# A change to a kernel

A Trainium2 kernel in Tile for eight cores. Each change is traced through the code before it is run; then its result is given, and at the end why.

## The inputs

From the reference program:

~~~python
D_MODEL = 1024
BATCH = 1
SEQ = 512
DEPTH = 1
HEAD_DIM = 64
N_MOBA_HEADS = 6
N_SB_HEADS = 6
N_MEM_HEADS = 4
MOBA_WIDTH = N_MOBA_HEADS * HEAD_DIM
SB_WIDTH = N_SB_HEADS * HEAD_DIM
MEM_WIDTH = N_MEM_HEADS * HEAD_DIM
N_MEM = 256
MOBA_BLOCK = 256
MOBA_TOPK = 3
MOBA_QCHUNK = 64
SB_QBLOCK = 128
N_BUCKETS = 32
MAX_DISTANCE = 128
N_GROUPS = 4
EXPERTS_PER_GROUP = 8
N_EXPERTS = N_GROUPS * EXPERTS_PER_GROUP
EXPERT_TOPK = 2
D_EXPERT = 512
MOE_BLOCK = 256
N_BRANCH = 3
PROJ_WIDTH = 3 * MOBA_WIDTH + 3 * SB_WIDTH + MEM_WIDTH + N_BRANCH * D_MODEL
DEEPNORM_ALPHA = (2.0 * DEPTH) ** 0.25
DEEPNORM_BETA = (8.0 * DEPTH) ** -0.25
LN_EPS = 1e-5
NEG = -1e30
kernel_name = "hybrid_moba_stickbreak_memxattn_hiermoe_deepnorm"
_drawn_inputs = setup_float32
def setup_float32(seed: int = 0) -> dict:
    key = jax.random.key(0)
    ks = jax.random.split(key, 20)
    f32 = jnp.float32
    L, D = DEPTH, D_MODEL
    def nrm(k, shape, scale):
        return jax.random.normal(k, shape, f32) * scale
    return {
        "x": nrm(ks[0], (BATCH, SEQ, D), 1.0),
        "mem": nrm(ks[1], (BATCH, N_MEM, D), 1.0),
        "w_in": nrm(ks[2], (L, D, PROJ_WIDTH), D ** -0.5),
        "w_mem_kv": nrm(ks[3], (L, D, 2 * MEM_WIDTH), D ** -0.5),
        "rel_bias": nrm(ks[4], (N_BUCKETS, N_MOBA_HEADS), 0.5),
        "w_br_moba": nrm(ks[5], (L, MOBA_WIDTH, D), MOBA_WIDTH ** -0.5),
        "w_br_sb": nrm(ks[6], (L, SB_WIDTH, D), SB_WIDTH ** -0.5),
        "w_br_mem": nrm(ks[7], (L, MEM_WIDTH, D), MEM_WIDTH ** -0.5),
        "w_out": nrm(ks[8], (L, D, D), D ** -0.5 * DEEPNORM_BETA),
        "ln1_g": 1.0 + nrm(ks[9], (L, D), 0.02),
        "ln1_b": nrm(ks[10], (L, D), 0.02),
        "w_router_group": nrm(ks[11], (L, D, N_GROUPS), D ** -0.5),
        "b_router_group": nrm(ks[12], (L, N_GROUPS), 0.01),
        "w_router_expert": nrm(ks[13], (L, D, N_EXPERTS), D ** -0.5),
        "b_router_expert": nrm(ks[14], (L, N_EXPERTS), 0.01),
        "w_gate": nrm(ks[15], (L, N_EXPERTS, D, D_EXPERT), D ** -0.5),
        "w_up": nrm(ks[16], (L, N_EXPERTS, D, D_EXPERT), D ** -0.5),
        "w_down": nrm(ks[17], (L, N_EXPERTS, D_EXPERT, D), D_EXPERT ** -0.5 * DEEPNORM_BETA),
        "ln2_g": 1.0 + nrm(ks[18], (L, D), 0.02),
        "ln2_b": nrm(ks[19], (L, D), 0.02),
    }
def setup_float32(seed=0):
    import zlib
    import numpy as np
    out = dict(_drawn_inputs(seed))
    spreads = {}
    factors = {'b_router_group': 7.592, 'b_router_expert': 7.561, 'ln2_g': 2.913, 'ln2_b': 2.842}
    for name, (base, spread) in spreads.items():
        noise = np.random.default_rng([zlib.crc32(name.encode()), seed]).standard_normal(out[name].shape)
        drawn = base * np.exp(spread * noise) if base else spread * noise
        out[name] = __import__('jax').numpy.asarray(drawn.astype(out[name].dtype))
    for name, factor in factors.items():
        out[name] = (out[name] * factor).astype(out[name].dtype)
    return out
def setup_inputs():
    return {k: jnp.asarray(v).astype(jnp.bfloat16) for k, v in setup_float32(0).items()}
~~~

## The kernel

This version passes the check below. Parts that the changes do not touch are left out, as marked.

~~~python
import math
from contextlib import ExitStack
import numpy as np
import ml_dtypes
from concourse import mybir
import concourse.bass as bass
from concourse.libnrt import PhysicalAddress, get_dma_mask_from_physical, logical_to_physical_core_id
ds = bass.ds
BF = mybir.dt.bfloat16
F32 = mybir.dt.float32
U32 = mybir.dt.uint32
ALU = mybir.AluOpType
ACT = mybir.ActivationFunctionType
AX = mybir.AxisListType
ALPHA = 2.0 ** 0.25
EPS = 1e-5
NEG = -1e30
C = 64
GROUPS = [list(range(8))]
def input_shard_spec():
    ax = ("core_a", "core_b", "hbm")
    return {
        "w_gate": (None, ax, None, None),
        "w_up": (None, ax, None, None),
        "w_down": (None, ax, None, None),
    }
def _bucket(rel):
    rel = np.maximum(rel, 0)
    relf = np.maximum(rel, 1).astype(np.float32)
    large = 16 + (np.log(relf / np.float32(16)) / np.float32(math.log(8.0)) * np.float32(16)).astype(np.int32)
    return np.where(rel < 16, rel, np.minimum(large, 31))
def _onehot():
    m = np.arange(384)
    rel = m - 127
    oh = np.zeros((33, 384))
    oh[_bucket(rel), m] = (rel >= 0).astype(np.float32)
    oh[31, :] -= 1.0
    oh[32, :] = rel < 0
    return oh.astype(ml_dtypes.bfloat16)
def kernel(tc, ins, outs):
    nc = tc.nc
    oh_d = nc.inline_tensor(_onehot(), name="const_oh")
    with tc.sbuf_pool(name="wt", bufs=1) as wp, tc.psum_pool(name="ps", bufs=7) as pp, \
# ... lines 44 to 47 left out
        def ps(name):
            return pp.tile([128, 512], F32, name=name, tag="ps")
        def psb(name):
            return pp.tile([128, 1024], BF, name=name, tag="ps")
        def after(ins, earlier):
            tc.add_manual_dep(ins.ins, earlier.ins.name,
                              mybir.DependencyInfo(mybir.DependencyClass.NoSync, mybir.DependencyReason.DATA), reason="order")
        def table(name, earlier):
            after(nc.scalar.preload_act_table_set(name), earlier)
# ... lines 57 to 62 left out
        dum = wp.tile([128, 512], BF, name="dum")
        nc.vector.memset(dum[:], 0.0)
        wps = wpp.tile([128, 512], F32, name="wps")
        def keep_busy(n, w=512, after=None):
            for _ in range(n):
                m = tc.keep_in_program_order(nc.tensor.matmul(wps[:, 0:w], dum[:, 0:128], dum[:, 0:w], start=True, stop=True))
                if after is not None:
                    tc.add_manual_dep(m.ins, after.ins.name,
                                      mybir.DependencyInfo(mybir.DependencyClass.Sync, mybir.DependencyReason.DATA), reason="paced")
                    after = None
        keep_busy(6)
        ca = wp.tile([128, 4, 128], BF, name="ca")
        cg = wp.tile([128, 2, 128], BF, name="cg")
        nc.gpsimd.memset(cg[:, 0, :], 1.0)
        IDN, ANT, NT, NEGM = (ca[:, i, :] for i in range(4))
        ONE, NO = cg[:, 0, :], cg[:, 1, :]
        cb = wp.tile([128, 224], BF, name="cb")
        US = cb[:, 0:128]
        IOT = cb[:, 128:192]
        IO32 = cb[0:64, 128:160]
        COLG = cb[0:64, 192:224]
        selh = wp.tile([2, 128], BF, name="selh")
        SELH = selh[:]
        def select(out, src, step, base, cm, op, fill=0.0):
            nc.gpsimd.affine_select(out=out, in_=src, pattern=[[step, 128]], compare_op=op, fill=fill, base=base, channel_multiplier=cm)
        select(IDN, ONE, -1, 0, 1, ALU.is_equal)
        win = ins["w_in"][0]
        wmk = ins["w_mem_kv"][0]
        x = sp.tile([128, 4, 1024], BF, name="x", tag="x")
# ... lines 92 to 94 left out
        W = sp.tile([128, 8, 3, 2, 64], BF, name="W")
        WM = sp.tile([128, 8, 4, 64], BF, name="WM")
        rb = wp.tile([33, 1], BF, name="rb")
        nc.vector.memset(rb[32:33, :], NEG)
        oh = wp.tile([33, 384], BF, name="oh")
        BAND = wp.tile([128, 240], BF, name="band")
        PAIR = wp.tile([128, 128], F32, name="pair")
        IDF = wp.tile([128, 128], F32, name="idf")
        lnr = wp.tile([2, 4, 512], BF, name="lnr")
        WRe = wp.tile([128, 2, 4, 32], BF, name="WRe")
        WRg = wp.tile([128, 2, 4, 4], BF, name="WRg")
        gb = wp.tile([128, 2, 2, 4], BF, name="gb")
        BRb = wp.tile([1, 40], BF, name="BRb")
        nc.gpsimd.memset(BRb[:], NEG)
        EPSC = wp.tile([128, 1], F32, name="epsc")[:]
        nc.gpsimd.memset(EPSC, EPS / ALPHA ** 2)
        small = []
        for i, nm in enumerate(("ln1_g", "ln1_b", "ln2_g", "ln2_b")):
# ... lines 113 to 118 left out
        def few(n):
            for _ in range(min(n, len(small))):
                o, i = small.pop(0)
                nc.sync.dma_start(out=o, in_=i)
        def head_w(t, b):
            o = b * 1152 + t * 384
            nc.sync.dma_start(out=W[:, :, t, b, :],
                              in_=win[:, ds(hab * 64 + o, 64)].rearrange("(k p) c -> p k c", p=128))
# ... lines 127 to 134 left out
        mem = sp.tile([128, 2, 1024], BF, name="mem")
# ... lines 136 to 145 left out
        WG = sp.tile([128, 8, 384], BF, name="WG")
# ... lines 147 to 149 left out
        WBR = sp.tile([128, 8, 512], BF, name="WBR")
        wchain = []
        wq = []
        def wdma(out, in_):
            wq.append((out, in_))
        def release(n, after=None):
            for _ in range(min(n, len(wq))):
# ... lines 157 to 159 left out
                if after is not None:
                    tc.add_manual_dep(d.ins, after.ins.name, dep, reason="weight stream stage")
                    after = None
                if wchain:
                    tc.add_manual_dep(d.ins, wchain[-1].ins.name,
                                      mybir.DependencyInfo(mybir.DependencyClass.NoSync, mybir.DependencyReason.DATA),
                                      reason="weight stream order")
                if len(wchain) >= 4:
                    tc.add_manual_dep(d.ins, wchain[-4].ins.name, dep, reason="weight stream depth")
# ... lines 169 to 173 left out
        WO = sp.tile([128, 4, 1024], BF, name="WO")
        for q in range(4):
            wdma(WO[:, q, :], ins["w_out"][0, ds(hp + q * 128, 128), :])
        EW = []
        def load_expert(pool, e):
            g = pool.tile([128, 8, 512], BF, name=f"wg{e}")
            u = pool.tile([128, 8, 512], BF, name=f"wu{e}")
            d = pool.tile([128, 4, 1024], BF, name=f"wd{e}")
            for t, nm in ((g, "w_gate"), (u, "w_up"), (d, "w_down")):
                v = ins[nm][0, e].rearrange("(k p) f -> p k f", p=128)
                n = v.shape[1] // 2
                if nm == "w_down":
                    for q in range(4):
                        f, h = q % 2, q // 2
                        if e == 3:
                            c = slice(q * 256, q * 256 + 256)
                            wdma(t[:, :, c], v[:, :, c])
                            continue
# ... lines 192 to 204 left out
        for e in range(3):
            load_expert(wp, e)
        left = 14
        while small:
# ... lines 209 to 212 left out
        xT = sp.tile([128, 8, 512], BF, name="xT")
        for j in range(4):
            t = psb("tr")
            for k in range(8):
                nc.tensor.transpose(t[:, k * 128:(k + 1) * 128], x[:, j, k * 128:(k + 1) * 128], IDN)
            tv = t[:].rearrange("p (k t) -> p k t", k=8)
            nc.vector.tensor_copy(xT[:, 0:4, j * 128:(j + 1) * 128], tv[:, 0:4, :])
            nc.scalar.copy(xT[:, 4:8, j * 128:(j + 1) * 128], tv[:, 4:8, :])
        xo = sp.tile([128, 8, 4, 16], BF, name="xo")
        nc.scalar.copy(xo[:], xT[:].rearrange("p k (j t) -> p k j t", j=4)[:, :, :, ds(own, 16)])
        nc.gpsimd.memset(NO, -1.0)
        select(ANT, ONE, 1, -127, 1, ALU.is_equal)
        select(NT, NO, -1, 0, 1, ALU.is_ge)
        nc.gpsimd.memset(NEGM, 0.0)
        select(NEGM, NEGM, 1, 0, -1, ALU.is_gt, NEG)
        select(US, ONE, 1, 0, -1, ALU.is_gt)
        nc.gpsimd.iota(IOT, pattern=[[1, 64]], base=0, channel_multiplier=0, allow_small_or_imprecise_dtypes=True)
        nc.gpsimd.iota(COLG, pattern=[[1, 4], [0, 8]], base=0, channel_multiplier=0, allow_small_or_imprecise_dtypes=True)
        select(SELH, ONE[0:2, :], 1, 0, -64, ALU.is_ge)
        select(SELH, SELH, -1, 63, 64, ALU.is_ge)
        nc.gpsimd.memset(BAND[:], 0.0)
        nc.gpsimd.tensor_copy(IDF[:], IDN)
        br_ps = ps("br_ps")
        nc.tensor.matmul(br_ps[0:1, 0:384], rb[:], oh[:], start=True, stop=True)
        brow = sp.tile([1, 384], BF, name="brow")
        nc.vector.tensor_copy(brow[:], br_ps[0:1, 0:384])
        H = sp.tile([128, 256], BF, name="H")
        bv = brow[:, 0:256]
        nc.scalar.dma_start(out=H[:], in_=bass.AP(bv.tensor, bv.offset, [list(bv.ap[0]), [1, 128], [1, 256]]))
        qT = sp.tile([128, 512], BF, name="qT")
        kTa = sp.tile([128, 512], BF, name="kTa")
        kTb = sp.tile([128, 512], BF, name="kTb")
        V = sp.tile([128, 4, 2, 64], BF, name="V")
        Vm = sp.tile([128, 2, 64], BF, name="Vm")
        qm = sp.tile([128, 512], BF, name="qm")
        km = sp.tile([128, 256], BF, name="km")
        nc.gpsimd.memset(kTa[64:128, :], 0.0)
        nc.gpsimd.memset(kTb[0:64, :], 0.0)
        p = ps("q")
        for k in range(8):
# ... lines 253 to 260 left out
        def vproj(j):
            for k in range(8):
                nc.tensor.matmul(pv[:, j * 128:(j + 1) * 128], xT[:, k, j * 128:(j + 1) * 128],
                                 W[:, k, 2].rearrange("p a c -> p (a c)"), start=(k == 0), stop=(k == 7))
        vproj(0)
        zps = {}
        SPm = sp.tile([128, 4, 512], BF, name="SPm")
        AP = sp.tile([128, 2, 4, 512], BF, name="AP", tag="x")
        AT, Pa = AP[:, 0], AP[:, 1]
        for kc in (3, 2, 1, 0):
            w = 512 - 128 * kc
            z = ps(f"z{kc}")
            nc.tensor.matmul(z[:, 0:w], kTb[:, kc * 128:(kc + 1) * 128], qT[:, kc * 128:512], start=True, stop=False)
            nc.tensor.matmul(z[:, 0:128], IDN, NEGM, start=False, stop=True)
            sp_last = nc.scalar.activation(SPm[:, kc, 0:w], z[:, 0:w], ACT.Softplus)
            zps[kc] = z
# ... lines 277 to 280 left out
        def gate(b):
            p = ps("g")
            for k in range(8):
                nc.tensor.matmul(p[:], WG[:, k, b * 128:(b + 1) * 128], xT[:, k, :], start=(k == 0), stop=(k == 7))
            last = nc.scalar.activation(GT[:, b, :, :].rearrange("p s (j t) -> p j s t", j=4),
                                        p[:].rearrange("p (j s t) -> p j s t", j=4, s=8), ACT.Tanh, scale=0.5)
            return last
        GT = sp.tile([128, 3, 8, 64], BF, name="GT")
        mx = sp.tile([128, 4], F32, name="mx")
        nmx = sp.tile([128, 4], F32, name="nmx")
        rs = sp.tile([128, 4], F32, name="rs")
        def moba_scores(qc):
            w = 128 * (qc + 1)
            s = ps("s")
            nc.tensor.matmul(s[:, 0:w], qT[:, qc * 128:(qc + 1) * 128], kTa[:, 0:w], start=True, stop=False)
            k0 = max(0, qc - 1)
            for kc in range(k0, qc + 1):
                nc.tensor.matmul(s[:, kc * 128:(kc + 1) * 128], H[:, (qc - kc) * 128:(qc - kc + 1) * 128], ANT,
                                 start=False, stop=(kc == qc))
            nc.vector.reduce_max(mx[:, qc:qc + 1], s[:, 0:w], axis=AX.X)
            nc.vector.tensor_scalar(nmx[:, qc:qc + 1], mx[:, qc:qc + 1], -1.0, None, op0=ALU.mult)
            nc.scalar.activation(Pa[:, qc, 0:w], s[:, 0:w], ACT.Exp, bias=nmx[:, qc:qc + 1], accum_out=rs[:, qc:qc + 1])
        def sb_sum(kc):
            w = 512 - 128 * kc
            z = zps[kc]
            for k2 in range(3, kc, -1):
                nc.tensor.matmul(z[:, (k2 - kc) * 128:w], NO, SPm[:, k2, 0:512 - 128 * k2], start=False, stop=False, skip_group_check=True)
            nc.tensor.matmul(z[:, 0:w], NT, SPm[:, kc, 0:w], start=False, stop=True, skip_group_check=True)
            nc.scalar.activation(AT[:, kc, 0:w], z[:, 0:w], ACT.Exp)
        moba_scores(3)
# ... lines 311 to 317 left out
        mT = sp.tile([128, 8, 256], BF, name="mT")
        for j in range(2):
            t = psb("tr")
            for k in range(8):
                nc.tensor.transpose(t[:, k * 128:(k + 1) * 128], mem[:, j, k * 128:(k + 1) * 128], IDN)
            tv = t[:].rearrange("p (k t) -> p k t", k=8)
            nc.vector.tensor_copy(mT[:, :, j * 128:(j + 1) * 128], tv)
        nc.gpsimd.tensor_copy(WM[:, :, 2, :], WM[:, :, 1, :])
        p = ps("qm_ps")
        for k in range(4):
# ... lines 328 to 341 left out
        Yn = sp.tile([128, 4, 192], BF, name="Yn")
# ... lines 343 to 348 left out
        mm = sp.tile([128, 4], F32, name="mm")
        nmm = sp.tile([128, 4], F32, name="nmm")
        ms = sp.tile([128, 4], F32, name="ms")
        Pm = sp.tile([128, 4, 256], BF, name="Pm")
        for h2 in range(2):
            s = ps("sm")
            for q2 in range(2):
                qc = h2 * 2 + q2
                nc.tensor.matmul(s[:, q2 * 256:(q2 + 1) * 256], qm[:, qc * 128:(qc + 1) * 128], km[:], start=True, stop=True)
            nc.vector.reduce_max(mm[:, h2 * 2:h2 * 2 + 2], s[:].rearrange("p (a b) -> p a b", a=2), axis=AX.X)
            nc.vector.tensor_scalar(nmm[:, h2 * 2:h2 * 2 + 2], mm[:, h2 * 2:h2 * 2 + 2], -1.0, None, op0=ALU.mult)
# ... lines 360 to 363 left out
        PTa = sp.tile([128, 4, 512], BF, name="PTa")
        ya = ps("ya")
        t = psb("pt")
        for kc in range(4):
            nc.tensor.transpose(t[:, kc * 128:(kc + 1) * 128], Pa[:, 3, kc * 128:(kc + 1) * 128], IDN)
        for kc in range(3):
            nc.tensor.transpose(t[:, 512 + kc * 128:512 + (kc + 1) * 128], Pa[:, 2, kc * 128:(kc + 1) * 128], IDN)
        nc.scalar.copy(PTa[:, 3, :], t[:, 0:512])
        nc.vector.tensor_copy(PTa[:, 2, 0:384], t[:, 512:896])
        t = psb("pt2")
        for qc in (1, 0):
            for kc in range(qc + 1):
                nc.tensor.transpose(t[:, (2 * qc + kc) * 128:(2 * qc + kc + 1) * 128], Pa[:, qc, kc * 128:(kc + 1) * 128], IDN)
        nc.vector.tensor_copy(PTa[:, 1, 0:256], t[:, 256:512])
        nc.vector.tensor_copy(PTa[:, 0, 0:128], t[:, 0:128])
# ... lines 379 to 383 left out
        ra = sp.tile([128, 4], F32, name="ra")
# ... lines 385 to 387 left out
        PTm = sp.tile([128, 4, 2, 128], BF, name="PTm")
        t = psb("ptm")
        for qc in range(4):
            for kc in range(2):
                nc.tensor.transpose(t[:, (2 * qc + kc) * 128:(2 * qc + kc + 1) * 128], Pm[:, qc, kc * 128:(kc + 1) * 128], IDN)
        nc.vector.tensor_copy(PTm[:].rearrange("p a b c -> p (a b c)"), t[:])
        gate(1)
# ... lines 395 to 399 left out
        rm = sp.tile([128, 4], F32, name="rm")
# ... lines 401 to 405 left out
        Gr = sp.tile([128, 3, 4, 128], BF, name="Gr")
        Yr = sp.tile([128, 3, 8, 64], BF, name="Yr")
        PMs = sp.tile([128, 2, 256], F32, name="PMs")
        PR = sp.tile([128, 2, 256], F32, name="PR")
        def cores(arm):
            base = arm.logical - arm.logical % 8
            return arm.logical % 8, [logical_to_physical_core_id(base + q, arm.node_id_4) for q in range(8)]
        def masks(phys, q):
            m = [get_dma_mask_from_physical(phys[q], d) for d in phys]
            far = min(m, key=lambda v: bin(v).count("1"))
            return [v if v == far else v & ~far or v for v in m]
        def send(cc, arm, phys, sem, pieces, whole=False):
            q = arm.logical % 8
            m = [get_dma_mask_from_physical(phys[q], d) for d in phys] if whole else masks(phys, q)
            groups = {}
            for S, a, b in pieces:
                dst = PhysicalAddress.from_phys(phys[S], node_id=arm.node_id_4)
                groups.setdefault(m[S], []).append(([a], [bass.Dst(b, rid=dst.rid, pnc=dst.pnc, write_sem=sem.sem)]))
            cc.remote_dma_fused([bass.RemoteDMATransfer(dma_engine_mask=k, pieces=v) for k, v in groups.items()])
        def lanes(phys, q, r):
            return bin(masks(phys, q)[r]).count("1")
        mixcc = es_mix.enter_context(tc.collective(replica_groups=GROUPS, shared_outs=[Gr[:], Yr[:], PR[:]], sems=5))
        for arm in tc.SwitchCoreId([mybir.EngineType.Pool], n=128):
            r, phys = cores(arm)
            def send_y(t3, sem):
                send(mixcc, arm, phys, sem, [(S, Yn[T * 16:T * 16 + 16, j, t3 * 64:t3 * 64 + 64],
                                              Yr[w * 64 + j * 16:w * 64 + j * 16 + 16, t3, r, :])
                                             for S in range(8) for w, T in ((0, S ^ 1), (1, S)) for j in range(4)])
            def send_g(b):
                g = 3 * r + b
                send(mixcc, arm, phys, mixcc.sems[2], [(S, GT[:, b, T, :], Gr[:, g // 8, g % 4, w * 64:w * 64 + 64])
                                                       for S in range(g % 8 // 4, 8, 2) for w, T in ((0, S ^ 1), (1, S))])
# ... lines 438 to 446 left out
            mixcc.wait_inc(mixcc.sems[2], sum(lanes(phys, g // 3, r) for g in range(24) if g % 8 // 4 == r % 2), acquire=[Gr[:]])
        pace = tc.keep_in_program_order(nc.tensor.matmul(wps[:], dum[:, 0:128], dum[:], start=True, stop=True))
        release(7, pace)
        table("natural_log_exp_and_others", last_tanh)
        LN = wp.tile([128, 4, 512], BF, name="LN")
        def ln_rows(i, later=None):
            p = ps("lnp")
            nc.tensor.matmul(p[:], SELH, lnr[:, i, :], start=True, stop=True)
            c = nc.scalar.copy(LN[:, i, :], p[:])
            if later is not None:
                after(c, later)
        yT = sp.tile([128, 8, 128], BF, name="yT")
        tp = [psb("ytp0"), psb("ytp1")]
        for i in range(8):
            b = i // 3
            tc.keep_in_program_order(nc.tensor.transpose(
                tp[i // 4][:, i % 4 * 128:i % 4 * 128 + 128],
                Yr[:, b, 2 * (i - 3 * b):2 * (i - 3 * b) + 2, :].rearrange("p a c -> p (a c)"), IDN))
        for i in range(2):
            nc.vector.tensor_scalar(yT[:, 4 * i:4 * i + 4], tp[i][:, 0:512].rearrange("p (i t) -> p i t", i=4), 0.5 / ALPHA, None,
# ... lines 467 to 476 left out
        WRb = sp.tile([128, 8, 40], BF, name="WRb")
        nc.gpsimd.memset(WRb[:], 0.0)
        nc.gpsimd.tensor_copy(WRb[:, :, 0:4], WRg[:].rearrange("p h k c -> p (h k) c"))
        nc.gpsimd.tensor_copy(WRb[:, :, 8:40], WRe[:].rearrange("p h k c -> p (h k) c"))
        WRx = wp.tile([128, 8, 40], F32, name="WRx")
        gcb = sp.tile([128, 2, 8, 64], BF, name="gcb")
        gbv = gb[:].rearrange("p i h k -> p i (h k)")
        nc.gpsimd.tensor_tensor(WRx[:], WRb[:], gbv[:, 0].unsqueeze(2).to_broadcast([128, 8, 40]), op=ALU.mult)
        for i in range(2):
            nc.gpsimd.tensor_copy(gcb[:, i], gbv[:, i].unsqueeze(2).to_broadcast([128, 8, 64]))
        p = ps("s12")
        nc.tensor.matmul(p[0:64, 40:80], ONE[0:1, 0:64], BRb[:], start=True, stop=False)
        for k in range(8):
            nc.tensor.matmul(p[0:64, 40:80], gcb[:, 1, k, :], WRb[:, k, :], start=False, stop=(k == 7))
        for k in range(8):
            nc.tensor.matmul(p[0:64, 0:40], gcb[:, 0, k, :], WRb[:, k, :], start=(k == 0), stop=(k == 7))
        S12 = wp.tile([64, 80], F32, name="S12")
        nc.scalar.copy(S12[:], p[0:64, 0:80])
        mg = sp.tile([128, 2, 4, 64], BF, name="mg")
        tb = sp.tile([128, 3, 2, 4, 64], BF, name="tb")
        Gv = Gr[:].rearrange("p b c (w t) -> p b w c t", w=2)
        def gated(b, w):
            tc.keep_in_program_order(nc.vector.scalar_tensor_tensor(
                tb[:, b, w], Gv[:, b, w], 1.0, brp[b][:, w], op0=ALU.add, op1=ALU.mult))
        def gsum(o, i0, i1):
            tc.keep_in_program_order(nc.vector.tensor_tensor(o, i0, i1, op=ALU.add))
        for w in range(2):
            gated(0, w)
            gated(1, w)
            gsum(tb[:, 0, w], tb[:, 0, w], tb[:, 1, w])
            gated(2, w)
            gsum(mg[:, w], tb[:, 0, w], tb[:, 2, w])
        def half_mix(w, mix, first):
            for c in range(4):
                for q in range(2):
                    for h in range(2):
                        o = h * 512 + q * 256
                        nc.tensor.matmul(mix[q][h * 64:(h + 1) * 64, 0:256], mg[:, w, c, :], WO[:, c, o:o + 256],
                                         start=(first and c == 0), stop=(c == 3), skip_group_check=True)
        mix = [ps("mix0"), ps("mix1")]
        for q in range(2):
            for h in range(2):
                for i in range(2):
                    nc.tensor.matmul(mix[q][h * 64:(h + 1) * 64, i * 128:i * 128 + 128],
                                     xo[:, h * 4 + q * 2 + i].rearrange("p j t -> p (j t)"), IDN, start=(i == 0), stop=False,
                                     skip_group_check=True)
        pm = [ps("pm0"), ps("pm1")]
        half_mix(0, pm, True)
        for q in range(2):
            pmi = nc.scalar.copy(PMs[:, q], pm[q][:, 0:256])
            if q == 0:
                pm0 = pmi
        ln_rows(0, pmi)
        ln_rows(1, pmi)
        half_mix(1, mix, False)
        for arm in tc.SwitchCoreId([mybir.EngineType.Pool], n=128):
            r, phys = cores(arm)
            for q in range(2):
                send(mixcc, arm, phys, mixcc.sems[3 + q], [(r ^ 1, PMs[:, q], PR[:, q])], whole=True)
            for q in range(2):
                mixcc.wait_inc(mixcc.sems[3 + q], bin(get_dma_mask_from_physical(phys[r ^ 1], phys[r])).count("1"), acquire=[PR[:, q]])
        es_mix.close()
        release(7, pm0)
        bsum = wp.tile([128, 16], F32, name="bsum")
        nc.vector.reduce_sum(bsum[:], IDF[:].rearrange("p (b c) -> p c b", b=8), axis=AX.X)
        nc.vector.tensor_copy(BAND[:, 112:128], bsum[:])
        nc.gpsimd.tensor_tensor(PAIR[:, 0:64], IDF[:, 0:64], IDF[:, 64:128], op=ALU.add)
        nc.gpsimd.tensor_scalar(PAIR[:, 64:128], PAIR[:, 0:64], 1.0 / 1024, None, op0=ALU.mult)
        nc.gpsimd.tensor_copy(PAIR[:, 0:64], PAIR[:, 64:128])
        def ln_finish(sps):
            mo = wp.tile([128, 4], F32, name="mo", bufs=2)
            nc.vector.tensor_scalar(mo[:, 2:3], sps[:, 0:1], sps[:, 0:1], sps[:, 1:2], op0=ALU.mult, op1=ALU.subtract)
            tc.keep_in_program_order(nc.scalar.activation(mo[:, 2:3], mo[:, 2:3], ACT.Ln, scale=-1.0, bias=EPSC))
            nc.scalar.activation(mo[:, 3:4], mo[:, 2:3], ACT.Exp, scale=-0.5)
            return mo, sps[:, 0:1]
        mxs = wp.tile([128, 2, 256], F32, name="mxs")
        def ln_pair(m4):
            sps = ps("sps")
            for c in range(2):
                tc.keep_in_program_order(nc.tensor.matmul(sps[:, 0:2], PAIR[:], m4[:, c, :], start=(c == 0), stop=(c == 1)))
            return sps
        m4 = wp.tile([128, 2, 2], F32, name="m4", bufs=2)
        sq = wp.tile([128, 2, 256], F32, name="sq")
        mxf = mxs[:].rearrange("p q d -> p (q d)")
        for q in range(2):
            nc.vector.tensor_tensor_reduce(mxs[:, q], mix[q][:, 0:256], PR[:, q], 1.0, 0.0, op0=ALU.add, op1=ALU.add, accum_out=m4[:, q, 0:1])
            nc.scalar.activation(sq[:, q], mxs[:, q], ACT.Square, accum_out=m4[:, q, 1:2])
        rp = [ps("rp0"), ps("rp1")]
        for k in range(4):
            tc.keep_in_program_order(nc.tensor.transpose(rp[k // 2][:, (k % 2) * 128:(k % 2 + 1) * 128], mxf[:, k:512:4], IDF[:]))
        sps = ln_pair(m4)
        es.close()
        es = ExitStack()
        sp = es.enter_context(tc.sbuf_pool(name="late", bufs=1, reuse_waits="tile"))
        load_expert(sp, 3)
        rT = sp.tile([128, 4, 128], F32, name="rT")
        nc.vector.tensor_copy(rT[:, 0:2, :], rp[0][:, 0:256].rearrange("p (k t) -> p k t", k=2))
        tc.keep_in_program_order(nc.scalar.copy(rT[:, 2:4, :], rp[1][:, 0:256].rearrange("p (k t) -> p k t", k=2)))
        lg = ps("lg")
        for k in range(4):
            for h in range(2):
                nc.tensor.matmul(lg[0:64, 0:40], rT[:, k, h * 64:(h + 1) * 64], WRx[:, h * 4 + k, :],
                                 start=(k == 0 and h == 0), stop=(k == 3 and h == 1))
        x1b = sp.tile([128, 512], BF, name="x1b")
        x1l = sp.tile([128, 512], BF, name="x1l")
        mo, mean = ln_finish(sps)
        xr = sp.tile([128, 512], F32, name="xr")
        x1 = sp.tile([128, 512], F32, name="x1")
        L = sp.tile([64, 40], F32, name="L")
        ed0 = sp.tile([64, 1], F32, name="nr")[:]
        g8 = sp.tile([64, 8], F32, name="g8")
        gi8 = sp.tile([64, 8], U32, name="gi8")
        inorder = tc.keep_in_program_order
        inorder(nc.vector.scalar_tensor_tensor(xr[:], mxf, mean, LN[:, 0, :], op0=ALU.subtract, op1=ALU.mult))
        inorder(nc.vector.tensor_scalar(ed0, mo[0:64, 3:4], -1.0, None, op0=ALU.mult))
        inorder(nc.vector.scalar_tensor_tensor(x1b[:], xr[:], mo[:, 3:4], LN[:, 1, :], op0=ALU.mult, op1=ALU.add))
        inorder(nc.vector.scalar_tensor_tensor(L[:], S12[:, 0:40], mean[0:64], lg[0:64, 0:40], op0=ALU.mult, op1=ALU.subtract))
        inorder(nc.vector.scalar_tensor_tensor(L[:], L[:], ed0, S12[:, 40:80], op0=ALU.mult, op1=ALU.add))
        ev = inorder(nc.vector.max(g8[:], L[:, 0:8]))
        keep_busy(3, after=ev)
        inorder(nc.vector.max_index(gi8[:], g8[:], L[:, 0:8]))
        gf = sp.tile([64, 1], F32, name="gf")
        inorder(nc.vector.tensor_copy(gf[:], gi8[:, 0:1]))
        gd = sp.tile([64, 4], F32, name="gd")
        ge = sp.tile([64, 4], F32, name="ge")
        gs = sp.tile([64, 1], F32, name="gs")
        Lm = sp.tile([64, 32], F32, name="Lm")
# ... lines 604 to 607 left out
        e8 = sp.tile([64, 8], F32, name="e8")
        ei8 = sp.tile([64, 8], U32, name="ei8")
        ev = nc.vector.max(e8[:], Lm[:])
        keep_busy(4, after=ev)
        nc.vector.max_index(ei8[:], e8[:], Lm[:])
        ef = sp.tile([64, 2], F32, name="ef")
        ed = sp.tile([64, 4], F32, name="ed")
        nc.vector.tensor_tensor(ed[:, 0:1], e8[:, 1:2], e8[:, 0:1], op=ALU.subtract)
        last_exp = nc.scalar.activation(ed[:, 1:2], ed[:, 0:1], ACT.Exp)
        H1 = sp.tile([64, 32], F32, name="H1")
        H2 = sp.tile([64, 32], F32, name="H2")
# ... lines 619 to 624 left out
        Gd = sp.tile([64, 32], F32, name="Gd")
# ... lines 626 to 629 left out
        keep_busy(2, after=gdi)
        G4 = sp.tile([128, 4, 4], F32, name="G4")
        Mk = sp.tile([128, 5, 4], BF, name="Mk")
        nc.gpsimd.memset(Mk[:, 4], 0.0)
        thr = sp.tile([1, 512 // C - 1], F32, name="thr")
        for i in range(512 // C - 1):
            nc.gpsimd.memset(thr[:, i:i + 1], float(C * (i + 1)))
        X1r = sp.tile([128, 4, 2, 512], BF, name="X1r")
        with tc.collective(replica_groups=GROUPS, shared_outs=[G4[:], X1r[:]], sems=2) as cc:
            sem, sem2 = cc.sems
            for q in range(2):
                for h in range(2):
                    c = slice(q * 256, q * 256 + 256)
                    cc.remote_dma_broadcast_einops(X1r[:, :, h, c], x1b[h * 64:(h + 1) * 64, c], remote_sem=sem,
                                                   repeat="R (j p) f -> S (R p) j f", sizes={"j": 4})
# ... lines 645 to 650 left out
        ps0 = sp.tile([128, 4, 4], F32, name="ps0")
        nc.vector.tensor_scalar(ps0[:], Mk[:, 0:4], -1e6, 1e6, op0=ALU.mult, op1=ALU.add)
        pos = ps("pos")
        nc.tensor.matmul(pos[:, 0:20], US, Mk[:].rearrange("p j e -> p (j e)"), start=True, stop=False, skip_group_check=True)
        for j in range(4):
            nc.tensor.matmul(pos[:, (j + 1) * 4:20], ONE, Mk[:, j, :].unsqueeze(1).to_broadcast([128, 4 - j, 4]),
                             start=False, stop=(j == 3), skip_group_check=True)
        keep_busy(2)
        keep_busy(1, 256)
        ps4 = sp.tile([128, 4, 4], F32, name="ps4")
        nc.vector.tensor_tensor(ps4[:], ps0[:], pos[:, 0:16].rearrange("p (j e) -> p j e", j=4), op=ALU.add)
        G4b = sp.tile([128, 4, 4], BF, name="G4b")
        nc.vector.tensor_copy(G4b[:], G4[:])
        P = sp.tile([128, 4, 4, C], BF, name="P")
# ... lines 665 to 667 left out
        x1i = nc.vector.scalar_tensor_tensor(x1[:], xr[:], mo[:, 3:4], LN[:, 1, :], op0=ALU.mult, op1=ALU.add)
        nc.gpsimd.tensor_tensor(x1l[:], x1[:], x1b[:], op=ALU.subtract)
        tc.add_manual_dep(x1i.ins, lastP.ins.name, mybir.DependencyInfo(mybir.DependencyClass.NoSync, mybir.DependencyReason.DATA),
                          reason="after dispatch")
        cm = sp.tile([1, 1], F32, name="cm")
        nc.vector.reduce_max(cm[:], pos[0:1, 16:20], axis=AX.X)
        past = sp.tile([1, 512 // C - 1], F32, name="past")
        nc.vector.tensor_scalar(past[:], thr[:], cm[:], None, op0=ALU.is_lt)
        nrf = sp.tile([1, 1], F32, name="nrf")
        nc.vector.reduce_sum(nrf[:], past[:], axis=AX.X)
        nri = sp.tile([1, 1], mybir.dt.int32, name="nri")
        nc.vector.tensor_copy(nri[:], nrf[:])
        XG = sp.tile([128, 2, 8, 128], BF, name="XG")
        PT = sp.tile([128, 3, 4, 128], BF, name="PT")
        gsl = sp.tile([128, 3], F32, name="gsl")
        Ys = sp.tile([128, 2, 1024], BF, name="Ys")
        def dispatch(P):
            for pr in range(2):
# ... lines 686 to 705 left out
                for j in range(4):
                    nc.tensor.transpose(t[:, j * 128:(j + 1) * 128], P[:, j, 2 * pr:2 * pr + 2, :].rearrange("p e c -> p (e c)"), IDN)
                nc.vector.tensor_copy(PT[:, pr], t[:, 0:512].rearrange("p (j t) -> p j t", j=4))
                if pr:
                    for i in range(2):
                        nc.gpsimd.tensor_copy(PT[64 - i * 64:128 - i * 64, 2], PT[i * 64:i * 64 + 64, 1])
        dispatch(P)
        Part = sp.tile([128, 4, 1024], BF, name="Part")
        Rr = sp.tile([128, 4, 1024], BF, name="Rr")
        def gate_up(e, extra=None, pw=None):
            pw = pw or [ps("pg"), ps("pu")]
            paced = e == 3 and extra is None
            for w in range(2):
                p = pw[w]
                for i in range(32):
                    k, f = (i // 4, i % 4) if paced else (i % 8, i // 8)
                    nc.tensor.matmul(p[:, f * 64:f * 64 + 64], EW[e][w][:, k, f * 128:(f + 1) * 128],
                                     XG[:, e // 2, k, (e % 2) * 64:(e % 2) * 64 + 64],
                                     start=(i == 0 if paced else k == 0), stop=(k == 7), skip_group_check=True)
            sg = sp.tile([128, 256], F32, name="sg", bufs=2)
            a = nc.scalar.activation(sg[:], pw[0][:, 0:256], ACT.Silu)
            hh = sp.tile([128, 4, 64], BF, name="hh" if extra is None else "hhx", bufs=4)
            nc.vector.tensor_tensor(hh[:].rearrange("p f c -> p (f c)"), sg[:], pw[1][:, 0:256], op=ALU.mult)
            return hh, a
        pinned = [False]
        def pin(f):
            return (lambda *a, **k: tc.keep_in_program_order(f(*a, **k))) if pinned[0] else f
        def down(pr, hh, py, h):
            for f in range(4):
                for i in range(2):
                    nc.tensor.matmul(py[i * 64:i * 64 + 64, :], hh[i][:, f, :], EW[2 * pr + i][2][:, f, h * 512:(h + 1) * 512],
                                     start=(f == 0), stop=(f == 3), skip_group_check=True)
        def down2(hh, py, h):
            v = EW[2][2][:, :, h * 512:(h + 1) * 512].rearrange("p f (q a c) -> p f q a c", q=2, a=2)
            for f in range(4):
                for i in range(2):
                    nc.tensor.matmul(py[i * 64:i * 64 + 64, 0:256], hh[:, f, :], v[:, f, :, 1 - i, :],
                                     start=(f == 0), stop=(f == 3), skip_group_check=True)
            o = Ys[:, 1, h * 512:(h + 1) * 512].rearrange("p (q a c) -> p q a c", q=2, a=2)
            pv = py[:, 0:256].rearrange("p (q c) -> p q c", q=2)
            nc.scalar.activation(o[0:64, :, 1, :], pv[0:64], ACT.Copy, scale=gsl[0:64, 1:2])
            nc.vector.tensor_scalar(o[64:128, :, 0, :], pv[64:128], gsl[64:128, 1:2], None, op0=ALU.mult)
        def down3(hh, pys, q):
            t = slice(q * 128, q * 128 + 128)
            for f in range(4):
                for i in range(2):
                    pin(nc.tensor.matmul)(pys[i if q == 3 else q % 2][i * 64:i * 64 + 64, t], hh[:, f, :],
                                          EW[3][2][:, f, q * 256 + i * 128:q * 256 + i * 128 + 128],
                                          start=(f == 0), stop=(f == 3), skip_group_check=True)
            o = q * 256
            for i in range(2):
                r = slice(i * 64, i * 64 + 64)
                d = Ys[r, 1, o + i * 128:o + i * 128 + 128]
                b = i if q == 3 else q % 2
# ... lines 760 to 763 left out
        def scale(pr, py, h):
            o = h * 512
            if pr:
                for i in range(2):
                    r = slice(i * 64, i * 64 + 64)
                    nc.scalar.activation(Ys[r, 1, o:o + 512], py[r, :], ACT.Copy, scale=gsl[r, 1 + i:2 + i])
            else:
                nc.scalar.activation(Ys[:, 0, o:o + 512], py[:], ACT.Copy, scale=gsl[:, 0:1])
        def back(pr, j, h, p):
            pin(nc.tensor.matmul)(p[:], PT[:, pr, j, :], Ys[:, pr, h * 512:(h + 1) * 512], start=(pr == 0), stop=(pr == 1),
                             skip_group_check=True)
        def overflow(nr):
            PartX = sp.tile([128, 4, 1024], BF, name="PartX")
            nc.gpsimd.memset(PartX[:], 0.0)
            psr = sp.tile([128, 4, 4], F32, name="psr")
            nc.vector.tensor_copy(psr[:], ps4[:])
            PX = sp.tile([128, 4, 4, C], BF, name="PX")
            with tc.For_i(0, nr):
# ... lines 782 to 786 left out
                for pr in range(2):
                    hx = [gate_up(2 * pr + i, True)[0] for i in range(2)]
                    for h in range(2):
                        py = ps("py")
# ... lines 791 to 800 left out
        def first(again=None):
            hh = [gate_up(e, again)[0] for e in range(3)]
            for h in range(2):
                py = ps("py")
                down(0, hh, py, h)
                scale(0, py, h)
            for h in range(2):
                down2(hh[2], ps("py"), h)
        first()
        y2 = sp.tile([128, 2, 256], BF, name="y2")
        warm = sp.tile([128, 2, 8], BF, name="warm")
        def combine(cc, PartX):
# ... lines 813 to 819 left out
            X0 = sp.tile([128, 2, 512], F32, name="X0", bufs=2)
# ... lines 821 to 823 left out
                    nc.vector.tensor_tensor(X0[:, j], pys[j][:], PartX[:, 2 * j + 1, 512:1024], op=ALU.add)
                elif j:
                    nc.vector.tensor_copy(X0[:, j], pys[j][:])
                else:
                    nc.scalar.copy(X0[:, j], pys[j][:])
            h3, last_silu = gate_up(3, pw=pw)
            table("natural_log_exp_and_others", last_silu)
            a1 = [ps("acc") for j in range(4)]
            acc.append([a1[1], a1[0], a1[2], a1[3]])
            pinned[0] = True
            back(0, 0, 1, acc[1][0])
            def evac(q, j):
                a = acc[q // 2][j][:, q % 2 * 256:q % 2 * 256 + 256]
                c = slice(q * 256, q * 256 + 256)
                if q >= 2 and j % 2:
                    nc.vector.tensor_tensor(Part[:, j, c], a, X0[:, j // 2, q % 2 * 256:q % 2 * 256 + 256], op=ALU.add)
                elif PartX is not None:
                    nc.vector.tensor_tensor(Part[:, j, c], a, PartX[:, j, c], op=ALU.add)
                elif q < 2 and j % 2:
                    nc.vector.tensor_copy(Part[:, j, c], a)
                else:
                    nc.scalar.copy(Part[:, j, c], a)
            esem = [cc.sems[i] for i in (0, 1, 2, 3, 10)]
            def gather(q):
                h, c = q // 2, slice(q % 2 * 256, q % 2 * 256 + 256)
                for j in range(4):
                    for i in range(2):
                        n = q % 2 * 256 + i * 128
                        pin(nc.tensor.matmul)(acc[h][j][:, n:n + 128], PT[:, 2 - i, j, :],
                                              Ys[:, 1, h * 512 + n:h * 512 + n + 128],
                                              start=(q >= 2 and j % 2 == 1), stop=True, skip_group_check=True)
                    evac(q, j)
                    if j % 2:
                        o = slice(q * 256, q * 256 + 256)
                        cc.remote_dma_broadcast_einops(Rr[:, j - 1:j + 1, o], Part[:, j - 1:j + 1, o],
                                                       remote_sem=esem[4 if q == 3 and j == 3 else q],
                                                       rearrange="R (S p) j d -> S (R p) j d")
            down3(h3, pys, 0)
            back(0, 2, 1, acc[1][2])
            down3(h3, pys, 1)
            gather(0)
            down3(h3, pys, 2)
            gather(1)
            down3(h3, pys, 3)
            gather(2)
            gather(3)
            zf = [ps("zf0"), ps("zf1")]
            for c in range(2):
                cs = slice(c * 256, c * 256 + 256)
                for i, xx in enumerate((x1b, x1l)):
                    for r in range(0, 128, 32):
                        pin(nc.tensor.matmul)(zf[c][r:r + 32, 0:256], IDN[:, r:r + 32], xx[:, cs], start=(i == 0), stop=False,
                                              skip_group_check=True, tile_position=(0, r))
            pinned[0] = False
            for q in range(4):
                o = slice(q * 256, q * 256 + 256)
                if q < 3:
                    cc.wait_inc(esem[q], 32, acquire=[Rr[:, :, o]])
                else:
                    cc.wait_inc(esem[3], 16, acquire=[Rr[:, 0:2, o]])
                    cc.wait_inc(esem[4], 16, acquire=[Rr[:, 2:4, o]])
            for h in range(2):
                for c in range(2):
                    for j in range(4):
                        o, r = 112 - j % 2 * 16, h * 64 + j // 2 * 32
                        nc.tensor.matmul(zf[c][r:r + 32, 0:256], BAND[:, o:o + 32], Rr[:, j, h * 512 + c * 256:h * 512 + c * 256 + 256],
                                         start=False, stop=(j % 2 == 1), skip_group_check=True, tile_position=(0, r))
            m4 = wp.tile([128, 2, 2], F32, name="m4", bufs=2)
            zs = sp.tile([128, 2, 256], F32, name="zs")
            nc.scalar.activation(zs[:, 0], zf[0][:, 0:256], ACT.Copy, accum_out=m4[:, 0, 0:1])
            nc.vector.tensor_scalar(zs[:, 1], zf[1][:, 0:256], 1.0, 0.0, op0=ALU.mult, op1=ALU.add, accum_out=m4[:, 1, 0:1])
            nc.scalar.activation(sq[:, 0], zf[0][:, 0:256], ACT.Square, accum_out=m4[:, 0, 1:2])
            nc.vector.tensor_tensor_reduce(sq[:, 1], zs[:, 1], zs[:, 1], 1.0, 0.0, op0=ALU.mult, op1=ALU.add, accum_out=m4[:, 1, 1:2])
            sps = ln_pair(m4)
            mo2, mean2 = ln_finish(sps)
            xr2 = sp.tile([128, 2, 256], F32, name="xr2")
            for c in range(2):
                tc.keep_in_program_order(nc.vector.scalar_tensor_tensor(
                    xr2[:, c], zf[c][:, 0:256], mean2, LN[:, 2, c * 256:c * 256 + 256], op0=ALU.subtract, op1=ALU.mult))
                tc.keep_in_program_order(nc.vector.scalar_tensor_tensor(
                    y2[:, c], xr2[:, c], mo2[:, 3:4], LN[:, 3, c * 256:c * 256 + 256], op0=ALU.mult, op1=ALU.add))
        nr = nc.values_load(nri[0:1, 0:1], engines=mybir.ALL_ENGINES, min_val=0, max_val=512 // C - 1)
        Ft = sp.tile([128, 2, 2, 4, 256], BF, name="F")
        nc.gpsimd.memset(Ft[:], 0.0)
        F = Ft[:]
        with tc.collective(replica_groups=GROUPS, shared_outs=[Rr[:], warm[:], F], sems=11) as cc:
            with tc.If(nr > 0, preferred_fallthrough_block=False) as cmp:
                PartX = overflow(nr)
                dispatch(P)
                first(True)
                combine(cc, PartX)
            with cmp.Else():
                combine(cc, None)
            fsem = [cc.sems[i] for i in (5, 6, 8, 9)]
            cc.remote_dma_broadcast_einops(warm[:, 1, :], dum[:, 0:8], remote_sem=cc.sems[7], rearrange="R p S -> S p R")
            cc.wait_inc(cc.sems[7], 16, acquire=[warm[:, 1, :]])
            for arm in tc.SwitchCoreId([mybir.EngineType.Pool], n=128):
                r = arm.logical % 8
                base = arm.logical - r
                dst = PhysicalAddress.from_phys(logical_to_physical_core_id(base, arm.node_id_4), node_id=arm.node_id_4)
                mask = get_dma_mask_from_physical(arm.pa.phys, dst.phys)
                for c in range(2):
                    for h in range(2):
                        cc.remote_dma_fused([bass.RemoteDMATransfer(
                            dma_engine_mask=mask,
                            pieces=[([y2[h * 64 + j * 16:h * 64 + j * 16 + 16, c, :]],
                                     [bass.Dst(F[r * 16:r * 16 + 16, c, h, j, :], rid=dst.rid, pnc=dst.pnc,
                                               write_sem=fsem[c * 2 + h].sem)])
                                    for j in range(4)])])
                if r == 0:
                    total = 0
                    for q in range(8):
                        src = logical_to_physical_core_id(base + q, arm.node_id_4)
                        total += bin(get_dma_mask_from_physical(src, dst.phys)).count("1")
                    for c in range(2):
                        for h in range(2):
                            cc.wait_inc(fsem[c * 2 + h], total, acquire=[F[:, c, h]])
        ov = outs[0][0].rearrange("(j p) (h c d) -> p c j h d", p=128, h=2, c=2)
        for c in range(2):
            for h in range(2):
                eng = nc.sync if h == 0 else nc.scalar
                eng.dma_start(out=ov[:, c, :, h], in_=F[:, c, h])
        es.close()
~~~

## The check

Each version is built for the chip and then run in the instruction-level simulator with its race detector on. The run must end, and the outputs must be finite and agree with the reference within bounds. A version can fail by a data race, a semaphore race, a deadlock, NaN or inf, wrong values, a read of memory that it has not written, or a refusal by the build. The simulator fills memory that was never written with NaN and refuses most reads of bytes that still belong to an earlier tile. Tile gives a tile its slot at its first write; tiles of one tag take their slots in the order in which the code first writes them, while other ready work may be reordered; a deadlock over slots is found when the kernel is built.

## Change 1, to the kernel above

~~~diff
--- before.py
+++ after.py
@@ -872,7 +872,8 @@
                 cs = slice(c * 256, c * 256 + 256)
                 for i, xx in enumerate((x1b, x1l)):
                     for r in range(0, 128, 32):
-                        pin(nc.tensor.matmul)(zf[c][r:r + 32, 0:256], IDN[:, r:r + 32], xx[:, cs], start=(i == 0), stop=False,
+                        own4 = IDN.rearrange("p (h b a t) -> p h a b t", h=2, b=2, a=2)[:, r // 64, r // 32 % 2]
+                        pin(nc.tensor.matmul)(zf[c][r:r + 32, 0:256], own4, xx[:, cs], start=(i == 0), stop=False,
                                               skip_group_check=True, tile_position=(0, r))
             pinned[0] = False
             for q in range(4):
@@ -885,9 +886,9 @@
             for h in range(2):
                 for c in range(2):
                     for j in range(4):
-                        o, r = 112 - j % 2 * 16, h * 64 + j // 2 * 32
+                        o, r = 112 - j // 2 * 16, h * 64 + j % 2 * 32
                         nc.tensor.matmul(zf[c][r:r + 32, 0:256], BAND[:, o:o + 32], Rr[:, j, h * 512 + c * 256:h * 512 + c * 256 + 256],
-                                         start=False, stop=(j % 2 == 1), skip_group_check=True, tile_position=(0, r))
+                                         start=False, stop=(j >= 2), skip_group_check=True, tile_position=(0, r))
             m4 = wp.tile([128, 2, 2], F32, name="m4", bufs=2)
             zs = sp.tile([128, 2, 256], F32, name="zs")
             nc.scalar.activation(zs[:, 0], zf[0][:, 0:256], ACT.Copy, accum_out=m4[:, 0, 0:1])
@@ -926,7 +927,7 @@
                     for h in range(2):
                         cc.remote_dma_fused([bass.RemoteDMATransfer(
                             dma_engine_mask=mask,
-                            pieces=[([y2[h * 64 + j * 16:h * 64 + j * 16 + 16, c, :]],
+                            pieces=[([y2[h * 64 + j % 2 * 32 + j // 2 * 16:h * 64 + j % 2 * 32 + j // 2 * 16 + 16, c, :]],
                                      [bass.Dst(F[r * 16:r * 16 + 16, c, h, j, :], rid=dst.rid, pnc=dst.pnc,
                                                write_sem=fsem[c * 2 + h].sem)])
                                     for j in range(4)])])
~~~

### Trace

1. Hunks in order.
 - Hunk 1: the stationary operand of the 16 matmuls over `x1b`/`x1l` becomes `own4`, a view of `IDN`, instead of `IDN[:, r:r + 32]`. The outputs stay `zf[c][r:r + 32, 0:256]`.
 - Hunk 2: `o`, `r` and `stop` of the 16 `BAND` matmuls swap the roles of `j // 2` and `j % 2`.
 - Hunk 3: the source partitions of the final `y2` pieces change. `F`, `fsem` and the masks stay. No tag, tile or semaphore is added.

2. Row layout before the residual. `mix[q][h * 64:...]` takes its stationary from `xo[...]` flattened as `(j t)`, so `x1b` row h*64 + 16j + t holds token block j, with h choosing the feature half. Hunks 2 and 3 suggest a new `zf` row, h*64 + 32(j%2) + 16(j//2) + t. Does `own4` produce it?

3. `IDN.rearrange("p (h b a t) -> p h a b t", ...)` has column = 64h + 32b + 16a + t, with t inferred as 128/8 = 16. Indexing `[:, r // 64, r // 32 % 2]` fixes h and a, leaving [128, 2, 16] over b and t.
 - r=0: columns 0..15, 32..47, meaning j=0 and j=2. Output rows 0..15 and 16..31.
 - r=32: a=1, columns 16..31, 48..63, meaning j=1 and j=3. Output rows 32..63.
 - r=96: h=1, a=1, columns 80..95, 112..127, which are j=1 and j=3 of the second half.
 Every row matches the layout of step 2. The letters a and b are swapped against the intuitive naming, but the offsets are right.

4. Is `own4` legal? It keeps dim 0 as the 128 partitions with the tensor's row step, and the later dims are (32, 2) and (1, 16) elements along the partition. The Trainium skill's SBUF page describes an operand as a start address plus step/count pairs of up to four dimensions, with partitions from dim 0 only, and this view fits. The largest column reached is 127, inside `IDN`. It has 32 columns, equal to the 32 output partitions. The dtype is BF against BF moving data. Whether the builder insists on a two-dimensional stationary is not shown by a printed line; the moving operand of the `pos` matmul is already multi-dimensional. A small risk remains. The bytes are those of `IDN`, written by `select(IDN, ...)` long before.

5. Hunk 2 by hand. `BAND[:, 112:128]` is `bsum`, which is 1 where p%16 equals the column; everything else is 0.
 - j=0: o=112, r=64h, sums land in rows r+0..15, zeros in r+16..31.
 - j=1: o=112, r=64h+32, rows 32..47 of the half.
 - j=2: o=96, r=64h, nonzero columns 16..31, rows 16..31.
 - j=3: o=96, r=64h+32, rows 48..63.
 Thus j lands at 32(j%2)+16(j//2), agreeing with step 3. The slice end is at most 144, below 240. Rr row R*16+t of block j carries the source core's token t, so the sum over R is the expected one.

6. Accumulation flags. Each r is one quadrant of bank `zf[c]`. `start=(i == 0)` opens it once per r with `x1b`, and `x1l` then adds. For the quadrant r=64h, j=0 then j=2 follow; `stop=(j >= 2)` marks the second. For r=64h+32, j=1 then j=3, likewise. No start occurs in the middle. Interleaving j=0 and j=1 touches different quadrants, and the stationary operands all start at partition 0, which is row tile 0 throughout, so the different-row-tile hazard is absent.

7. Are the received bytes still awaited? For q=3, `esem[3]` acquires `Rr[:, 0:2, o]` and `esem[4]` acquires `Rr[:, 2:4, o]`. Each matmul reads a single `Rr[:, j, ...]`, whose acquire is unchanged. Counts are untouched: 32, or 16 and 16.

8. Who else depends on the row order? `ln_pair` uses `PAIR`, which adds rows u and u+64. The permutation is the same inside both halves, so partners still hold the same token, and the statistics return to both. `LN[:, 2]` and `LN[:, 3]` come through `SELH`, which depends only on the half. `zs`, `sq`, `xr2` and `y2` work row by row. `X0` and `PartX` enter before the exchange, in the 128-token layout. Nothing here sees the old order.

9. Hunk 3: j=0 reads h*64+0, j=1 reads +32, j=2 reads +16, j=3 reads +48, 16 rows each. These are the blocks of step 5, sent to `F[r * 16:..., c, h, j, :]`. The four pieces cover all 64 rows once; the j=3, h=1 slice ends at 128. Piece count, bytes and masks are as before, so `total` on `fsem` still fits.

10. Weighing. The three permutations agree, and accumulation, waits and bounds close. The riskiest new access is the split stationary view `own4`; its offsets close by `[:, r // 64, r // 32 % 2]`, with only builder acceptance of three dimensions left. The forecast is a pass.

Verdict before the run: it passes the check (chance of passing: 90 in 100).

### Result

The version was refused by the build.

~~~text
AssertionError: matmul: the stationary operand (lhsT) lowers to [[512, 128], [32, 2], [1, 16]], which must be a [K, M] pattern with exactly one free dimension (got 3 dims including the partition dim); slice or rearrange lhsT so its free dims merge (the compiler back end: "RHS AP can only have one free dimension")
~~~

## Trying a fix

Step 4 left builder acceptance as a risk; the build settles it. The message gives the lowered `lhsT` as [[512, 128], [32, 2], [1, 16]]: 128 partitions with the row step of `ca`, then two blocks 32 columns apart, then 16 columns. That is `own4`, in which the fixed `a` separates the two `b` blocks, so the free dims cannot merge, while a stationary operand may have only one. The line defining `own4` sets it off. A repair can supply the same column order contiguously. Splitting each matmul into 16-column halves would start outputs off the 32-partition quadrants. A permuted identity, built once beside `IDF`, keeps the new row order. The `BAND` stationaries have one free dimension already.

~~~diff
--- before.py
+++ after.py
@@ -233,4 +233,8 @@
         nc.gpsimd.memset(BAND[:], 0.0)
         nc.gpsimd.tensor_copy(IDF[:], IDN)
+        IDP = wp.tile([128, 128], BF, name="idp")
+        for i in range(2):
+            nc.gpsimd.tensor_copy(IDP[:, i * 64:i * 64 + 64].rearrange("p (a b t) -> p a b t", a=2, b=2),
+                                  IDN[:, i * 64:i * 64 + 64].rearrange("p (b a t) -> p a b t", b=2, a=2))
         br_ps = ps("br_ps")
         nc.tensor.matmul(br_ps[0:1, 0:384], rb[:], oh[:], start=True, stop=True)
@@ -873,6 +877,5 @@
                 for i, xx in enumerate((x1b, x1l)):
                     for r in range(0, 128, 32):
-                        own4 = IDN.rearrange("p (h b a t) -> p h a b t", h=2, b=2, a=2)[:, r // 64, r // 32 % 2]
-                        pin(nc.tensor.matmul)(zf[c][r:r + 32, 0:256], own4, xx[:, cs], start=(i == 0), stop=False,
+                        pin(nc.tensor.matmul)(zf[c][r:r + 32, 0:256], IDP[:, r:r + 32], xx[:, cs], start=(i == 0), stop=False,
                                               skip_group_check=True, tile_position=(0, r))
             pinned[0] = False
~~~

`IDP[:, r:r + 32]` is contiguous and holds exactly the columns that `own4` named, so the refusal goes and the residual still meets the `BAND` sums. Each copy has three free dims, as the `xo` copy already has, and both write all 128 columns. The new risk is 256 bytes per partition in `wp`, next to pools of large tiles with left-out lines; a fault hidden behind the refusal is also possible. Both look small. Chance of passing: 90 in 100.

The patched version passed the check.

The run confirms that `IDP[:, r:r + 32]` is accepted as stationary operand, that the 256 bytes per partition fit in `wp`, and that hunks 2 and 3 agree with it; no run tested a hunk alone, and the patched version was not run on a chip. The patch cures the fault for the check. It keeps the new row order and gives up only the space and two Pool copies.

## Why change 1 failed

The rule comes from the message: for a matmul without `perf_mode`, as all are here, the build requires a stationary operand that lowers to the partition dim plus exactly one free dim. The moving operand and the operands of Pool copies may have more, which is why the permuted identity can be written through multi-dimensional views and then read as one run. The kernel before the change was protected by `IDN[:, r:r + 32]`, 32 adjacent columns.

On a chip. The build refuses this version, so no program exists and nothing reaches a chip.

The trace in hindsight. Step 4 went wrong. It concluded "this view fits" from the general limit of four dimensions, then left open whether the builder insists on a two-dimensional stationary and offered the `pos` matmul's moving operand as comfort. That operand, `Mk[:, j, :].unsqueeze(1).to_broadcast([128, 4 - j, 4])`, is the rhs and says nothing of lhsT. Step 10 named `own4` the riskiest access and closed its offsets, which answers correctness and not legality, and still forecast a pass.

The printed code hinted at the limit. The stationary operand of the first `mix` matmuls has two logical free dims and is flattened to one: `xo[:, h * 4 + q * 2 + i].rearrange("p j t -> p (j t)")`. Its dims merge into a single run of 64. That is a hint, not a proof.

The numbers of steps 3, 5, 6, 7 and 9 hold: column sets, `BAND` offsets 112 and 96, flags, waits and `y2` slices. The wording of step 5 on `Rr` is wrong: by `rearrange="R (S p) j d -> S (R p) j d"`, row R*16+t of block j holds core R's partial sum for the receiving core's token t, not a token of the source core. The sum over R is still the expected one. The patched version keeps hunks 2 and 3 as they were.

To carry over. When a change gives a matmul a new stationary operand, reduce its view to step/count pairs and require that the free dims merge into one; a multi-dimensional moving operand elsewhere does not show that lhsT may have the same form.
